# A change to a kernel

A Trainium2 kernel in raw Bass. Each change is traced through the code before it is run; then its result is given, and at the end why.

## The inputs

From the reference program:

~~~python
D_MODEL = 1024
BATCH = 1
SEQ = 128
DEPTH = 2
DEC_BATCH = 1
DEC_SEQ = 512
PAST_LEN = 128
GRID_W = 64
EPS = 1e-6
ROPE_BASE = 10000.0
Q_BLOCK = 128
N_BRANCH = 4
BRANCH_W = D_MODEL // 4
NA_HEADS = 4
NA_HEAD_DIM = 64
NA_KH = 8
NA_KW = 16
MLA_HEADS = 4
MLA_NOPE = 64
MLA_ROPE = 32
MLA_V = 64
MLA_Q_RANK = 384
MLA_KV_RANK = 256
DF_HEADS = 4
DF_HD = 32
DF_V = 64
SSM_HEADS = 4
SSM_P = 64
SSM_GROUPS = 2
SSM_N = 64
SSM_CONV = 3
SSM_CHUNK = 128
SSM_CONV_DIM = SSM_HEADS * SSM_P + 2 * SSM_GROUPS * SSM_N
N_EXPERTS = 16
EXPERT_FF = 1024
CAP_FACTOR = 2
IN_WIDTHS = (NA_HEADS * NA_HEAD_DIM, NA_HEADS * NA_HEAD_DIM, NA_HEADS * NA_HEAD_DIM,
             MLA_Q_RANK, MLA_KV_RANK, MLA_ROPE,
             DF_HEADS * 2 * DF_HD, DF_HEADS * 2 * DF_HD, DF_HEADS * DF_V,
             SSM_HEADS * SSM_P, SSM_HEADS * SSM_P, SSM_GROUPS * SSM_N, SSM_GROUPS * SSM_N, 2 * SSM_HEADS,
             N_BRANCH * D_MODEL)
IN_WIDTH = sum(IN_WIDTHS)
~~~

The reference program's inputs, by name, type and shape:

~~~text
x_prompt: float32 [1, 128, 1024]
x_sample: float32 [1, 512, 1024]
cache_na_k: float32 [1, 2, 128, 4, 64]
cache_na_v: float32 [1, 2, 128, 4, 64]
cache_mla_ckv: float32 [1, 2, 128, 256]
cache_mla_krope: float32 [1, 2, 128, 32]
cache_df_k: float32 [1, 2, 128, 4, 2, 32]
cache_df_v: float32 [1, 2, 128, 4, 64]
state_ssm: float32 [1, 2, 2, 4, 64, 64]
c: float32 [1, 1024]
c_ctx: float32 [1024]
mod_w: float32 [2, 1024, 6144]
mod_b: float32 [2, 6144]
norm1_g: float32 [2, 1024]
norm2_g: float32 [2, 1024]
w_in: float32 [2, 1024, 7080]
na_rel_bias: float32 [2, 4, 15, 31]
mla_q_norm_g: float32 [2, 384]
mla_kv_norm_g: float32 [2, 256]
mla_w_uq: float32 [2, 384, 384]
mla_w_ukv: float32 [2, 256, 512]
df_lambda: float32 [2, 4, 32]
df_subln_g: float32 [2, 64]
ssm_conv_w: float32 [2, 3, 512]
ssm_conv_b: float32 [2, 512]
ssm_dt_bias: float32 [2, 2, 4]
ssm_a_log: float32 [2, 2, 4]
ssm_d: float32 [2, 4]
ssm_norm_g: float32 [2, 256]
w_branch: float32 [2, 4, 256, 1024]
w_out: float32 [2, 1024, 1024]
router_w: float32 [2, 1024, 16]
exp_w_gate: float32 [2, 16, 1024, 1024]
exp_w_up: float32 [2, 16, 1024, 1024]
exp_w_down: float32 [2, 16, 1024, 1024]
final_norm_g: float32 [1024]
~~~

## The kernel

This version passes the check below. Parts that the changes do not touch are left out, as marked.

~~~python
import math
from contextlib import ExitStack, contextmanager
import numpy as np
import concourse.bass as bass
from concourse import mybir
F32 = mybir.dt.float32
F32R = mybir.dt.float32r
ALU = mybir.AluOpType
ACT = mybir.ActivationFunctionType
AXX = mybir.AxisListType.X
P = 128
D = 1024
KD = D // P
SAMPLE, PROMPT, CTX = 512, 128, 128
T = SAMPLE + PROMPT
NT = T // P
# ... lines 17 to 19 left out
GRID_W = 64
# ... lines 21 to 26 left out
SLOTS = CAP_S + CAP_P
# ... lines 28 to 35 left out
class Count:
    def __init__(self, sem):
        self.sem, self.n = sem, 0
# ... lines 39 to 42 left out
    def link(self, eng, ins):
        self.mark(ins)
        eng.wait_ge(self.sem, self.n)
class Load:
    def __init__(self, sem):
        self.sem, self.n = sem, 0
# ... lines 49 to 58 left out
        def sem(name):
            s = own.enter_context(nc.semaphore(name))
            sems.append(s.num)
            return s
        def sb(name, shape, dt=F32):
            return own.enter_context(nc.sbuf_tensor(name, shape, dt))
# ... lines 65 to 75 left out
C_ID, C_LE, C_GE, C_ROT, C_BLK, C_ONE, C_SLOT, C_WIN = 0, 128, 256, 384, 512, 640, 768, 768 + SLOTS
C_COS = C_WIN + GRID_W
C_SIN = C_COS + SAMPLE
C_TOK = C_SIN + SAMPLE
C_PAIR = C_TOK + NT
C_END = C_PAIR + 2
# ... lines 82 to 94 left out
def build(nc, io):
    with ExitStack() as whole:
        def sb(name, shape, dt=F32):
            return whole.enter_context(nc.sbuf_tensor(name, shape, dt))
        g = {}
        g["ps"] = whole.enter_context(nc.psum_tensor("ps", [P, 8, 512], F32))
        g["cst"] = sb("cst", [P, C_END])
# ... lines 102 to 113 left out
        with nc.sbuf_tensor("mod_raw", MOD_RAW, F32) as place:
# ... lines 115 to 118 left out
        with nc.Fori(0, DEPTH) as layer:
# ... lines 120 to 125 left out
                tensor(heads, "sz", [P, 2, T])
                tensor(heads, "dtr", [P, NT, 8])
                with ExitStack() as attn:
                    tensor(attn, "kt", [P, K_N, KEYS])
                    tensor(attn, "qt", [P, 4, T])
                    tensor(attn, "v", [P, 6, 512])
                    tensor(attn, "cq", [P, 3, T])
                    projections(nc, io, g, layer)
                    in_weights.close()
                    tensor(branches, "br", [P, 4, 2, T], side="right")
                    for name, shape in (("qn", [P, 2, T]), ("qr", [P, T]), ("kn", [P, 2, KEYS]), ("mv", [P, 6, 256]),
                                        ("bias", [P, HEADS, 16, GRID_W])):
                        tensor(attn, name, shape)
                    latent_heads(nc, io, g, layer)
                    attention(nc, io, g, layer)
                tensor(branches, "merge_raw", MERGE_RAW, side="right")
                ssm(nc, io, g, layer)
                heads.close()
                merge(nc, io, g, layer)
            norm(nc, g, "n2", g["gs2"], g["mod"][:, 24:32, :])
            with ExitStack() as moe:
                tensor(moe, "expert_raw", EXPERT_RAW)
                tensor(moe, "rows", [SLOTS, NE], mybir.dt.uint32)
                tensor(moe, "weight", [SLOTS, NE])
                with ExitStack() as route:
                    for name, shape in (("htok", [P, NT, D]), ("pos", [P, NT, NE]), ("aff", [P, NT, NE])):
                        tensor(route, name, shape)
                    router(nc, io, g, layer)
                    choose(nc, io, g)
                experts(nc, io, g, layer)
            add_experts(nc, io, g, layer)
        with nc.sbuf_tensor("mod_raw_last", MOD_RAW, F32):
            finish(nc, io, g)
MOD_RAW = [P, 4, KD, 512]
IN_RAW, MERGE_RAW, EXPERT_RAW = [P, 2, KD, 2 * P + 4], [P, 2, KD + 2, 2 * P], [P, 4, KD, 512]
FEATURE_UNITS = FEATURE_CHUNKS // 2
def load_mod(sp, io, g, layer, n):
    src = io["mod_w"][bass.ds(layer, 1)] if not isinstance(layer, int) else io["mod_w"][layer:layer + 1]
    sp.dma_start(g["mod_raw"][:, n % 4], src.rearrange("l (k p) n -> p (l k) n", p=P)[:, :, n * 512:(n + 1) * 512]).then_inc(
        g["mod_raw_loaded"][n % 4], 16)
def in_unit(i):
    return (i * 2 * P, 2 * P) if i < FEATURE_UNITS else (M_V + (i - FEATURE_UNITS) * IN_RAW[3], IN_RAW[3])
def load_in(sp, io, g, layer, i):
    c, n = in_unit(i)
    sp.dma_start(g["in_raw"][:, i % 2, :, 0:n], layer_row(io["w_mix"], layer).rearrange("(k p) n -> p k n", p=P)[:, :, c:c + n]).then_inc(
        g["in_raw_loaded"][i % 2], 16)
GATE_UNITS, OUT_UNITS = 4 * KD // 2, KD // 2
def merge_loads(i):
    return 32 if i < GATE_UNITS else 16
def load_merge(sp, io, g, layer, i):
    raw, loaded, W = g["merge_raw"][:, i % 2], g["merge_raw_loaded"][i % 2], MERGE_RAW[3]
    if i < GATE_UNITS:
        w_gate = layer_row(io["w_in"], layer)[:, O_GATE:IN_W].rearrange("(k p) n -> p k n", p=P)
        n, c = divmod(i * W, D)
        sp.dma_start(raw[:, 0:KD], w_gate[:, :, i * W:(i + 1) * W]).then_inc(loaded, 16)
        w_branch = layer_row(io["w_branch"], layer).rearrange("n (k p) d -> n p k d", p=P)
        sp.dma_start(raw[:, KD:KD + 2], w_branch[n][:, :, c:c + W]).then_inc(loaded, 16)
    else:
        c = (i - GATE_UNITS) * W
        sp.dma_start(raw[:, 0:KD], layer_row(io["w_out"], layer).rearrange("(k p) n -> p k n", p=P)[:, :, c:c + W]).then_inc(loaded, 16)
EXPERT_UNITS = 6
def load_expert(sp, io, g, layer, e, matrix, half, slot):
    src = io[("exp_w_gate", "exp_w_up", "exp_w_down")[matrix]][bass.ds(layer, 1)]
    src = src[:, e:e + 1] if isinstance(e, int) else src[:, bass.ds(e, 1)]
    columns = slice(half * 512, (half + 1) * 512)
    sp.dma_start(g["expert_raw"][:, slot], src.rearrange("l e (k p) n -> p (l e k) n", p=P)[:, :, columns]).then_inc(
        g["expert_raw_loaded"][slot], 16)
def begin(nc, io, g):
    with stage(nc) as (block, sem, sb):
        sb("mod_raw_begin", MOD_RAW)
        start_loads = Load(sem("start_loads"))
        @block.sync
        def _(sp):
            start_loads.start(sp, g["cst"][:], io["cst"])
            start_loads.start(sp, g["x"][:], io["x"])
            start_loads.start(sp, g["cond"][:], io["cond"])
            start_loads.start(sp, g["fin"][:], io["fin"])
            for n in range(MOD_RAW[1]):
                load_mod(sp, io, g, 0, n)
            sp.wait_ge(start_loads.sem, start_loads.total)
# ... lines 206 to 280 stand in the diff
                                         vec[:, V_MODB:V_MODB + 48].unsqueeze(2).broadcast_to([P, 48, 2]), ALU.add))
            for gs, first, gain in ((g["gs1"], 8, V_N1), (g["gs2"], 32, V_N2)):
                silu.mark(v.scalar_tensor_tensor(
                    out=gs[:], in0=mod[:, first:first + 8, :], scalar=1.0,
                    in1=vec[:, gain:gain + 8].unsqueeze(2).broadcast_to([P, KD, 2]), op0=ALU.add, op1=ALU.mult))
def norm(nc, g, name, gain, shift, fetch=None, store=None):
    ps, x, h, cst = g["ps"], g["x"], g["h"], g["cst"]
    with stage(nc) as (block, sem, sb):
        sq = sb(name + "_sq", [P, 4, T])
        ms = sb(name + "_ms", [P, T])
        root = sb(name + "_root", [P, T])
        rstd = sb(name + "_rstd", [P, T])
        xn = sb(name + "_xn", [P, 4, T])
        sq_ready, sq_used, ms_ready, root_ready, rstd_ready, xn_ready, h_ready = (
            sem(name + s) for s in ("_sq_ready", "_sq_used", "_ms_ready", "_root_ready", "_rstd_ready", "_xn_ready", "_h_ready"))
        h_prompt_ready, stored = sem(name + "_h_prompt_ready"), sem(name + "_stored")
        @block.sync
        def _(sp):
            if fetch:
                fetch(sp)
            if store is not None:
                for k in range(KD):
                    sp.wait_ge(h_ready, k + 1)
                    sp.dma_start(store[:, k], h[:, k]).then_inc(stored, 16)
                sp.wait_ge(stored, 16 * KD)
        @block.scalar
        def _(act):
            for k in range(KD):
                if k >= 4:
                    act.wait_ge(sq_used, k - 3)
                act.activation(sq[:, k % 4], x[:, k], ACT.Square).then_inc(sq_ready, 1)
            act.wait_ge(ms_ready, 1)
            act.activation(root[:], ms[:], ACT.Sqrt).then_inc(root_ready, 1)
            if shift is not None:
                for k in range(KD):
                    act.wait_ge(xn_ready, k + 1)
                    act.activation(h[:, k, 0:SAMPLE], xn[:, k % 4, 0:SAMPLE], ACT.Identity,
                                   bias=shift[:, k, 0:1], scale=gain[:, k, 0:1]).then_inc(h_ready, 1)
        @block.gpsimd
        def _(pool):
            if shift is not None:
                for k in range(KD):
                    pool.wait_ge(xn_ready, k + 1)
                    pool.tensor_scalar(h[:, k, SAMPLE:T], xn[:, k % 4, SAMPLE:T], gain[:, k, 1:2], shift[:, k, 1:2],
                                       ALU.mult, ALU.add).then_inc(h_prompt_ready, 1)
        @block.tensor
        def _(pe):
            for k in range(KD):
                pe.wait_ge(sq_ready, k + 1)
                pe.matmul(ps[:, 0, :], cst[:, C_ONE:C_ONE + P], sq[:, k % 4, 0:SAMPLE], start=(k == 0), stop=(k == KD - 1))
                pe.matmul(ps[:, 1, 0:PROMPT], cst[:, C_ONE:C_ONE + P], sq[:, k % 4, SAMPLE:T],
                          start=(k == 0), stop=(k == KD - 1)).then_inc(sq_used, 1)
        @block.vector
        def _(v):
            v.wait_ge(sq_used, KD)
            v.tensor_scalar(ms[:], ps[:, 0:2].rearrange("p a b -> p (a b)")[:, 0:T], 1.0 / D, EPS, ALU.mult, ALU.add).then_inc(ms_ready, 1)
            v.wait_ge(root_ready, 1)
            v.reciprocal(rstd[:], root[:]).then_inc(rstd_ready, 1)
            v.wait_ge(rstd_ready, 1)
            for k in range(KD):
                if shift is None:
                    v.scalar_tensor_tensor(out=h[:, k], in0=x[:, k], scalar=gain[:, k:k + 1], in1=rstd[:],
                                           op0=ALU.mult, op1=ALU.mult).then_inc(h_ready, 1)
                else:
                    if k >= 4:
                        v.wait_ge(h_ready, k - 3)
                        v.wait_ge(h_prompt_ready, k - 3)
                    v.tensor_tensor(xn[:, k % 4], x[:, k], rstd[:], ALU.mult).then_inc(xn_ready, 1)
def projections(nc, io, g, layer):
    ps, h = g["ps"], g["h"]
    kt, qt, v_sb, sx, sz = g["kt"], g["qt"], g["v"], g["sx"], g["sz"]
    raw, raw_loaded = g["in_raw"], g["in_raw_loaded"]
    RAW, SPLIT, WV = 2, 2, IN_RAW[3]
    NU = FEATURE_UNITS + 2
    HALF = T // 2
    HALVES = ((0, HALF, 0), (HALF, T, 1))
    def key(c):
        return [(kt[:, c, 0:HALF], 0, HALF, 0), (kt[:, c, HALF:SAMPLE], HALF, SAMPLE, 1), (kt[:, c, OWN_P:KEYS], SAMPLE, T, 1)]
    def conv(c):
        return [(sx[:, c, SX_S:SX_S + HALF], 0, HALF, 0), (sx[:, c, SX_S + HALF:SX_S + SAMPLE], HALF, SAMPLE, 1),
# ... lines 361 to 369 left out
    with stage(nc) as (block, sem, sb):
        whi = sb("in_w_hi", [P, SPLIT, KD, WV], F32R)
        wlo = sb("in_w_lo", [P, SPLIT, KD, WV], F32R)
        h_hi = sb("in_h_hi", [P, KD, T], F32R)
        h_lo = sb("in_h_lo", [P, KD, T], F32R)
        h_hi_ready, h_lo_ready, w_hi_ready, w_lo_ready, ctx_loaded, chunk_done, copied_v, copied_a, pads = (
# ... lines 376 to 379 left out
        def _(sp):
            ctx.start(sp, kt[:, :, SAMPLE:OWN_P], layer_row(io["ctx_k"], layer))
            ctx.start(sp, v_sb[:, 4, :], layer_row(io["ctx_v"], layer))
            for i in range(RAW, NU):
                sp.wait_ge(w_lo_ready, i - RAW + 1)
# ... lines 385 to 387 left out
        def _(pe):
# ... lines 389 to 391 left out
            for i in range(FEATURE_CHUNKS):
                s, b = (i // 2) % SPLIT, 2 * (i % 4)
                cols = slice((i % 2) * P, (i % 2 + 1) * P)
                if i % 2 == 0:
                    pe.wait_ge(w_lo_ready, i // 2 + 1)
                free_pair(i)
                for k in range(KD):
                    if i == 0:
                        pe.wait_ge(h_lo_ready, k + 1)
                    for a, z, o in HALVES:
                        dst = ps[:, b + o, 0:HALF]
                        pe.matmul(dst, whi[:, s, k, cols], h_hi[:, k, a:z], start=(k == 0), stop=False)
                        pe.matmul(dst, whi[:, s, k, cols], h_lo[:, k, a:z], start=False, stop=False)
                        last = pe.matmul(dst, wlo[:, s, k, cols], h_hi[:, k, a:z], start=False, stop=(k == KD - 1))
                last.then_inc(chunk_done, 1)
            pe.wait_ge(w_lo_ready, NU)
            for t in range(NT):
# ... lines 409 to 412 left out
                for k in range(KD):
                    for o in range(2):
                        s, dst = (FEATURE_UNITS + o) % SPLIT, ps[:, b + o, 0:WV]
                        pe.matmul(dst, h_hi[:, k, toks], whi[:, s, k, :], start=(k == 0), stop=False)
                        pe.matmul(dst, h_hi[:, k, toks], wlo[:, s, k, :], start=False, stop=False)
                        last = pe.matmul(dst, h_lo[:, k, toks], whi[:, s, k, :], start=False, stop=(k == KD - 1))
# ... lines 419 to 440 left out
        def _(v):
            def split_lo(i):
                v.wait_ge(w_hi_ready, i + 1)
                n = width(i)
                v.tensor_tensor(wlo[:, i % SPLIT, :, 0:n], raw[:, i % RAW, :, 0:n],
                                whi[:, i % SPLIT, :, 0:n].bitcast(F32), ALU.subtract).then_inc(w_lo_ready, 1)
            split_lo(0)
            for k in range(KD):
                v.wait_ge(h_hi_ready, k + 1)
                v.tensor_tensor(h_lo[:, k], h[:, k], h_hi[:, k].bitcast(F32), ALU.subtract).then_inc(h_lo_ready, 1)
# ... lines 451 to 453 left out
        def _(act):
            def split_hi(i):
                act.wait_ge(raw_loaded[i % RAW], layer * (16 * NU // RAW) + 16 * (i // RAW + 1))
# ... lines 457 to 459 left out
                act.activation(whi[:, i % SPLIT, :, 0:n], raw[:, i % RAW, :, 0:n], ACT.Copy).then_inc(w_hi_ready, 1)
            split_hi(0)
            for k in range(KD):
                act.activation(h_hi[:, k], h[:, k], ACT.Copy).then_inc(h_hi_ready, 1)
            split_hi(1)
            copy_out(act, 1, lambda o, i: act.activation(o, i, ACT.Copy), copied_a, split_hi)
# ... lines 466 to 470 left out
def latent_heads(nc, io, g, layer):
    ps, cst, vec, kt, qt, cq = g["ps"], g["cst"], g["vec"], g["kt"], g["qt"], g["cq"]
    qn, qr, kn, mv = g["qn"], g["qr"], g["kn"], g["mv"]
    SPLIT = ((0, SAMPLE, 0), (SAMPLE, T, OWN_P))
    def pair(b, n=T):
        return ps[:, b:b + 2].rearrange("p a b -> p (a b)")[:, 0:n]
    with stage(nc) as (block, sem, sb):
# ... lines 478 to 484 left out
        sq_ready, sums_done, ms_ready, root_ready, out_done = (
# ... lines 486 to 514 left out
        def _(pool):
            pool.wait_ge(bias_loaded, 16)
            flat = g["bias"][:].rearrange("p a b c -> p (a b) c")
            pool.tensor_tensor(flat, flat, cst[:, C_WIN:C_WIN + GRID_W].unsqueeze(1).broadcast_to([P, HEADS * 16, GRID_W]),
                               ALU.add).then_inc(bias_ready, 1)
        @block.scalar
        def _(act):
# ... lines 522 to 529 left out
            for i in range(NU):
                act.wait_ge(up_done, i + 1)
                for dst, a, z in units[i][0]:
                    act.activation(dst, pair(2 * (i % 3), z), ACT.Copy).then_inc(up_copied, 1)
        @block.tensor
        def _(pe):
            def turn_rotary(r):
                if r >= 2:
                    pe.wait_ge(rotated, 3 * (r - 2) + 2)
                pe.matmul(ps[:, 6 + r % 2, :], cst[:, C_ROT:C_ROT + P], rots[r], start=True, stop=True).then_inc(turned, 1)
# ... lines 540 to 542 left out
            for b, chunks in ((0, (0, 1, 2)), (2, (3, 4))):
                for a, z, bank in ((0, SAMPLE, b), (SAMPLE, T, b + 1)):
                    for c in chunks:
                        last = pe.matmul(ps[:, bank, 0:z - a], cst[:, C_ONE:C_ONE + P], sq[:, c, a:z],
                                         start=(c == chunks[0]), stop=(c == chunks[-1]))
            last.then_inc(sums_done, 1)
# ... lines 549 to 567 left out
        def _(v):
            def rotate(r):
# ... lines 570 to 573 left out
                v.tensor_tensor(xc[:, r % 2], buf, cst[:, C_COS:C_COS + SAMPLE], ALU.mult).then_inc(rotated, 1)
                v.tensor_tensor(xs[:, r % 2], ps[:, 6 + r % 2, :], cst[:, C_SIN:C_SIN + SAMPLE], ALU.mult).then_inc(rotated, 1)
# ... lines 576 to 579 left out
            v.wait_ge(sums_done, 1)
# ... lines 581 to 584 left out
            normed.link(v, v.reciprocal(rstd[:, 0], rstd[:, 0]))
# ... lines 586 to 588 left out
            normed.link(v, v.reciprocal(rstd[:, 1], rstd[:, 1]))
# ... lines 590 to 596 left out
def attention(nc, io, g, layer):
    ps, cst, vec, kt, qt, br = g["ps"], g["cst"], g["vec"], g["kt"], g["qt"], g["br"]
# ... lines 599 to 649 left out
    with stage(nc) as (block, sem, sb):
# ... lines 651 to 669 left out
        def _(pe):
# ... lines 671 to 689 left out
            def turn(u):
# ... lines 691 to 693 left out
                for b in range(length(u) // P):
                    last = pe.transpose(ps[:, 4:6].rearrange("p a b -> p (a b)")[:, b * P:(b + 1) * P],
                                        prob[:, u % 4, b * P:(b + 1) * P], cst[:, C_ID:C_ID + P])
# ... lines 697 to 719 left out
        def _(act):
# ... lines 721 to 734 left out
            def copy_turned(u):
# ... lines 736 to 740 left out
                act.activation(pt[:, o % 4, 0:n], ps[:, 4:6].rearrange("p a b -> p (a b)")[:, 0:n],
                               ACT.Copy).then_inc(turned_copied, 1)
# ... lines 743 to 751 left out
        def _(v):
            lam = vec[:, V_LAM:V_LAM + 128].rearrange("p (a b d) -> p a b d", a=2, b=2)
            chain.link(v, v.tensor_tensor(lp[:], lam[:, :, 0, :], lam[:, :, 1, :], ALU.mult))
            v.tensor_reduce(ls[:], lp[:], AXX, ALU.add).then_inc(lam_sum_ready, 1)
            v.wait_ge(lam_exp_ready, 1)
            chain.link(v, v.tensor_tensor(ld[:], le[:, 1:2], le[:, 0:1], ALU.subtract))
            chain.link(v, v.tensor_tensor(neglam[:], ld[:], vec[:, V_LI:V_LI + 1], ALU.subtract))
# ... lines 759 to 769 left out
            def maximum(u):
# ... lines 771 to 779 left out
                chain.link(v, v.tensor_reduce(mx[:, u % 4:u % 4 + 1], src, AXX, ALU.max))
                v.tensor_scalar(nm[:, u % 4:u % 4 + 1], mx[:, u % 4:u % 4 + 1], -1.0 if x["biased"] else -x["scale"],
                                None, ALU.mult).then_inc(neg_max_ready, 1)
            def normalise(u):
# ... lines 784 to 786 left out
                chain.link(v, v.reciprocal(r, rowsum[:, u % 4:u % 4 + 1]))
                if x["comp"] == 1:
                    chain.link(v, v.tensor_tensor(r, r, neglam[:, 0:1], ALU.mult))
# ... lines 790 to 794 left out
            def copy_out(p):
                rows = out_rows(p)
                x = units[ends(p)[0]]
                v.wait_ge(pair_out_done, p + 1)
                v.tensor_copy(br[rows, x["branch"], x["hd"] // 2, x["t"] * P:(x["t"] + 1) * P],
                              ps[rows, out_bank(p), 0:P]).then_inc(pair_out_copied, 1)
# ... lines 801 to 811 left out
def ssm(nc, io, g, layer):
    ps, cst, vec, sx, sz, br = g["ps"], g["cst"], g["vec"], g["sx"], g["sz"], g["br"]
# ... lines 814 to 816 left out
    with stage(nc) as (block, sem, sb):
# ... lines 818 to 865 left out
        def _(act):
# ... lines 867 to 877 left out
            for t in range(NT):
                act.wait_ge(tok_turned, t + 1)
                act.activation(xtok[:, t, :], ps[:, t % 2, 0:384], ACT.Copy).then_inc(tok_copied, 1)
            def repeat(s):
# ... lines 882 to 884 left out
                act.activation(arep[:, s % 2], a8[:, t, 4 * dr:4 * dr + 4].unsqueeze(2).broadcast_to([P, 4, P]),
                               ACT.Copy).then_inc(rep_ready, 1)
# ... lines 887 to 917 left out
        def _(pe):
            pe.wait_ge(df_sq_ready, 1)
            for c in range(2):
                pe.matmul(ps[:, 4 + 2 * c, :], cst[:, C_BLK:C_BLK + P], dsq[:, c, 0:SAMPLE], start=True, stop=True)
                last = pe.matmul(ps[:, 5, c * PROMPT:(c + 1) * PROMPT], cst[:, C_BLK:C_BLK + P], dsq[:, c, SAMPLE:T], start=True, stop=True)
            last.then_inc(df_sums_done, 1)
            pe.wait_ge(conv_silu, 1)
            for t in range(NT):
                if t >= 2:
                    pe.wait_ge(tok_copied, t - 1)
                for c in range(3):
                    last = pe.transpose(ps[:, t % 2, c * P:(c + 1) * P], xc[:, c, pcol(t):pcol(t) + P], cst[:, C_ID:C_ID + P])
                last.then_inc(tok_turned, 1)
            pe.wait_ge(a_ready, 1)
            for dr, tri in ((0, C_LE), (1, C_GE)):
                last = pe.matmul(ps[:, 2, 20 * dr:20 * dr + 20].rearrange("p (a b) -> p a b", a=NT), cst[:, tri:tri + P],
# ... lines 934 to 945 left out
            def decays(s):
# ... lines 947 to 950 left out
                for hd in range(4):
                    last = pe.matmul(along(s)[:, hd, :], arep[:, s % 2, hd, :], cst[:, tri:tri + P], start=True, stop=True)
# ... lines 953 to 972 left out
            for a, z, bank in ((0, SAMPLE, 0), (SAMPLE, T, 1)):
                for c in range(2):
                    last = pe.matmul(ps[:, bank, 0:z - a], cst[:, C_ONE:C_ONE + P], ysq[:, c, a:z], start=(c == 0), stop=(c == 1))
            last.then_inc(ysum_done, 1)
        @block.vector
        def _(v):
            link = lambda ins: chain.link(v, ins)
            link(v.tensor_tensor(dtu[:], g["dtr"][:], vec[:, V_DTB:V_DTB + 8].unsqueeze(1).broadcast_to([P, NT, 8]), ALU.add))
            link(v.tensor_scalar(dtn[:], dtu[:], -1.0, None, ALU.mult))
            v.tensor_tensor(dtn[:], dtu[:], dtn[:], ALU.min).then_inc(dt_arg, 1)
            for c in range(4):
# ... lines 984 to 989 left out
                link(v.tensor_scalar(xc[:, c], sx[:, c, 0:CW], w[0], vec[:, V_CB + c:V_CB + c + 1], ALU.mult, ALU.add))
                link(v.scalar_tensor_tensor(out=xc[:, c], in0=sx[:, c, 1:1 + CW], scalar=w[1], in1=xc[:, c], op0=ALU.mult, op1=ALU.add))
                ins = v.scalar_tensor_tensor(out=xc[:, c], in0=sx[:, c, 2:2 + CW], scalar=w[2], in1=xc[:, c], op0=ALU.mult, op1=ALU.add)
# ... lines 993 to 998 left out
            def scale_df(c):
                link(v.reciprocal(drstd[:, c], drstd[:, c]))
# ... lines 1001 to 1003 left out
            link(v.tensor_scalar(sub[:], vec[:, V_SUB:V_SUB + 1], vec[:, V_LI + 1:V_LI + 2], None, ALU.mult))
            scale_df(0)
            v.wait_ge(conv_tanh, 1)
            link(v.tensor_scalar(th[:], th[:], 0.5, 0.5, ALU.mult, ALU.add))
            v.tensor_tensor(xc[:], xc[:], th[:], ALU.mult).then_inc(conv_silu, 1)
            v.wait_ge(dt_ln, 1)
            link(v.scalar_tensor_tensor(out=dt[:], in0=dtu[:], scalar=0.0, in1=dtl[:], op0=ALU.max, op1=ALU.add))
# ... lines 1011 to 1013 left out
            link(v.tensor_scalar(thz[:], thz[:], 0.5, 0.5, ALU.mult, ALU.add))
            link(v.tensor_tensor(sz[:], sz[:], thz[:], ALU.mult))
# ... lines 1016 to 1024 left out
            for t in range(NT):
                v.wait_ge(bc_done, t + 1)
                for dr, tri in ((0, C_LE), (1, C_GE)):
                    last = v.tensor_tensor(gm[:, t, dr], ps[:, bc_banks(t)[0]:bc_banks(t)[1] + 1, 0:P],
                                           cst[:, tri:tri + P].unsqueeze(1).broadcast_to([P, 2, P]), ALU.mult)
                last.then_inc(bc_read, 1)
            link(v.memset(state[:, 1], 0.0))
# ... lines 1032 to 1043 left out
            def mixing(s):
# ... lines 1045 to 1047 left out
                link(v.tensor_tensor(we[:, h], we[:, h], dt[:, t, 4 * dr:4 * dr + 4], ALU.mult))
# ... lines 1049 to 1055 left out
            def update(s):
# ... lines 1057 to 1063 left out
                for gr in range(2):
                    lo = 64 * gr
                    for m in range(2):
                        hd = 2 * gr + m
                        st = state[lo:lo + 64, t // 4, dr, m, :]
                        ins = v.scalar_tensor_tensor(out=st, in0=st, scalar=e0[lo:lo + 64, s % 3, hd, lc:lc + 1],
# ... lines 1070 to 1086 left out
            link(v.reciprocal(yroot, yroot))
# ... lines 1088 to 1090 left out
def merge(nc, io, g, layer):
    ps, x, h, br, mod = g["ps"], g["x"], g["h"], g["br"], g["mod"]
    raw, raw_loaded = g["merge_raw"], g["merge_raw_loaded"]
    RAW, SPLIT, PER = 2, 2, 2
    NU = GATE_UNITS + OUT_UNITS
    chunks = [(n, d) for n in range(4) for d in range(KD)]
    NC = len(chunks)
# ... lines 1098 to 1104 left out
    with stage(nc) as (block, sem, sb):
        whi = sb("merge_w_hi", [P, SPLIT, KD + 2, P], F32R)
        wlo = sb("merge_w_lo", [P, SPLIT, KD + 2, P], F32R)
# ... lines 1108 to 1115 left out
        (h_hi_ready, h_lo_ready, br_hi_ready, br_lo_ready, w_hi_ready, w_lo_ready, added, mix_hi_ready, mix_lo_ready,
         gate_done, proj_done, tanh_done, gated, out_done, x_added) = (
            sem("merge_" + n) for n in (
                "h_hi_ready", "h_lo_ready", "br_hi_ready", "br_lo_ready", "w_hi_ready", "w_lo_ready", "added", "mix_hi_ready",
                "mix_lo_ready", "gate_done", "proj_done", "tanh_done", "gated", "out_done", "x_added"))
        chain = Count(sem("merge_vector_chain"))
        total = sum(merge_loads(i) for i in range(0, NU, RAW))
        loaded = [sum(merge_loads(b) for b in range(i % RAW, i + 1, RAW)) for i in range(NU)]
        assert total == loaded[-1] == loaded[-2]
        def chunk_weights(split, c):
            rows = KD + 2 if c < NC else KD
            return split[:, c % SPLIT, 0:rows], raw[:, c // PER % RAW, 0:rows, (c % PER) * P:(c % PER + 1) * P]
# ... lines 1128 to 1130 left out
        def _(sp):
            for i in range(RAW, NU):
                sp.wait_ge(w_lo_ready, PER * (i - RAW + 1))
                load_merge(sp, io, g, layer, i)
        @block.tensor
        def _(pe):
# ... lines 1137 to 1140 left out
            for u, (n, d) in enumerate(chunks):
                s = u % SPLIT
                pe.wait_ge(w_lo_ready, u + 1)
                if u >= 2:
                    pe.wait_ge(tanh_done, u - 1)
                for k in range(KD):
                    if u == 0:
                        pe.wait_ge(h_lo_ready, k + 1)
                    for a, z, o in HALVES:
                        last = product(ps[:, 2 * (u % 2) + o, 0:z - a], h_hi[:, k, a:z], h_lo[:, k, a:z],
                                       whi[:, s, k, :], wlo[:, s, k, :], k == 0, k == KD - 1)
# ... lines 1152 to 1156 left out
                for k in range(2):
                    for a, z, o in HALVES:
                        last = product(ps[:, 4 + 2 * (u % 2) + o, 0:z - a], bm_hi[:, 2 * n + k, a:z], bm_lo[:, 2 * n + k, a:z],
                                       whi[:, s, KD + k, :], wlo[:, s, KD + k, :], k == 0, k == 1)
                last.then_inc(proj_done, 1)
            for d in range(KD):
                s = (NC + d) % SPLIT
                pe.wait_ge(w_lo_ready, NC + d + 1)
# ... lines 1165 to 1168 left out
                else:
                    pe.wait_ge(tanh_done, NC - 1 + d)
                for k in range(KD):
                    if d == 0:
                        pe.wait_ge(mix_lo_ready, k + 1)
                    for a, z, o in HALVES:
                        last = product(ps[:, 2 * (d % 4) + o, 0:z - a], bm_hi[:, mix_slot(k), a:z], bm_lo[:, mix_slot(k), a:z],
                                       whi[:, s, k, :], wlo[:, s, k, :], k == 0, k == KD - 1)
                last.then_inc(out_done, 1)
        @block.scalar
        def _(act):
            def split_hi(c):
                act.wait_ge(raw_loaded[c // PER % RAW], layer * total + loaded[c // PER])
# ... lines 1182 to 1186 left out
                hi, src = chunk_weights(whi, c)
                act.activation(hi, src, ACT.Copy).then_inc(w_hi_ready, 1)
            def mix_split_hi(d):
# ... lines 1190 to 1192 left out
                act.activation(bm_hi[:, mix_slot(d)], mix[:, d], ACT.Copy).then_inc(mix_hi_ready, 1)
            split_hi(0)
            for k in range(KD):
                act.activation(h_hi[:, k], h[:, k], ACT.Copy).then_inc(h_hi_ready, 1)
            for k in range(KD):
                act.activation(bm_hi[:, k], flat_br[:, k], ACT.Copy).then_inc(br_hi_ready, 1)
            split_hi(1)
            for u, (n, d) in enumerate(chunks):
# ... lines 1201 to 1205 left out
                act.activation(halves(th[:, u % 3]), pair(2 * (u % 2)), ACT.Tanh, scale=0.5).then_inc(tanh_done, 1)
# ... lines 1207 to 1213 left out
        def _(v):
            def split_lo(c):
                v.wait_ge(w_hi_ready, c + 1)
                (lo, src), (hi, _) = chunk_weights(wlo, c), chunk_weights(whi, c)
                v.tensor_tensor(lo, src, hi.bitcast(F32), ALU.subtract).then_inc(w_lo_ready, 1)
            def mix_split_lo(d):
                v.wait_ge(mix_hi_ready, d + 1)
                v.tensor_tensor(bm_lo[:, mix_slot(d)], mix[:, d], bm_hi[:, mix_slot(d)].bitcast(F32), ALU.subtract).then_inc(mix_lo_ready, 1)
            chain.mark(v.tensor_scalar(half_gate[:], mod[:, 16:16 + KD, :], 0.5, None, ALU.mult))
            split_lo(0)
            for k in range(KD):
                v.wait_ge(h_hi_ready, k + 1)
                v.tensor_tensor(h_lo[:, k], h[:, k], h_hi[:, k].bitcast(F32), ALU.subtract).then_inc(h_lo_ready, 1)
            for k in range(KD):
                v.wait_ge(br_hi_ready, k + 1)
                v.tensor_tensor(bm_lo[:, k], flat_br[:, k], bm_hi[:, k].bitcast(F32), ALU.subtract).then_inc(br_lo_ready, 1)
            split_lo(1)
            for u, (n, d) in enumerate(chunks):
                v.wait_ge(tanh_done, u + 1)
# ... lines 1233 to 1251 left out
def router(nc, io, g, layer):
    ps, cst, h, htok, pos, aff = g["ps"], g["cst"], g["h"], g["htok"], g["pos"], g["aff"]
    with stage(nc) as (block, sem, sb):
# ... lines 1255 to 1267 left out
        rw_loaded, rows_done, rows_copied, logits_done, tok_turned, tok_copied, arg_ready, exp_done, aff_ready, aff_turned, slot_ready, slot_turned = (
            sem("router_" + n) for n in ("w_loaded", "rows_done", "rows_copied", "logits_done", "tok_turned", "tok_copied", "arg_ready", "exp_done",
# ... lines 1270 to 1290 left out
        def _(pe):
# ... lines 1292 to 1295 left out
            last.then_inc(rows_done, 1)
            for t in range(NT):
                if t == 1:
                    pe.wait_ge(rows_copied, 1)
                    for tt in range(NT):
                        last = pe.transpose(ps[:, 6, NE * tt:NE * tt + NE], logit_rows[:, tt * P:(tt + 1) * P], cst[0:NE, C_ID:C_ID + NE])
# ... lines 1302 to 1304 left out
                for k in range(KD):
                    last = pe.transpose(ps[:, 2 * (t % 2) + k // 4, (k % 4) * P:(k % 4 + 1) * P],
                                        h[:, k, t * P:(t + 1) * P], cst[:, C_ID:C_ID + P])
                last.then_inc(tok_turned, 1)
                if t == 1:
                    pe.wait_ge(aff_ready, 1)
                    for tt in range(NT):
                        last = pe.transpose(ps[0:NE, 4 + tt // 4, (tt % 4) * P:(tt % 4 + 1) * P], aff[:, tt, 0:NE], cst[:, C_ID:C_ID + P])
                    last.then_inc(aff_turned, 1)
            pe.wait_ge(slot_ready, 1)
            for t in range(NT):
                last = pe.transpose(ps[:, 7, NE * t:NE * t + NE], slot[:, t * P:(t + 1) * P], cst[0:NE, C_ID:C_ID + NE])
            last.then_inc(slot_turned, 1)
        @block.scalar
        def _(act):
            act.wait_ge(arg_ready, 1)
            act.activation(e[:], e[:], ACT.Exp).then_inc(exp_done, 1)
            for t in range(NT):
                act.wait_ge(tok_turned, t + 1)
                act.activation(htok[:, t, :], ps[:, 2 * (t % 2):2 * (t % 2) + 2].rearrange("p a b -> p (a b)"),
                               ACT.Copy).then_inc(tok_copied, 1)
        @block.vector
        def _(v):
            link = lambda ins: chain.link(v, ins)
            logits = ps[:, 6, 0:NT * NE].rearrange("p (a b) -> p a b", a=NT)
            chain.mark(v.memset(ones[:], 1.0))
            v.wait_ge(rows_done, 1)
            v.tensor_copy(logit_rows[:], ps[0:NE, 4:6].rearrange("p a b -> p (a b)")[:, 0:T]).then_inc(rows_copied, 1)
            v.wait_ge(logits_done, 1)
            link(v.tensor_reduce(mx[:], logits, AXX, ALU.max))
            v.tensor_tensor(e[:], logits, mx[:].unsqueeze(2).broadcast_to([P, NT, NE]), ALU.subtract).then_inc(arg_ready, 1)
            v.wait_ge(exp_done, 1)
            link(v.tensor_reduce(su[:], e[:], AXX, ALU.add))
            link(v.reciprocal(rc[:], su[:]))
            v.tensor_tensor(aff[:, :, 0:NE], e[:], rc[:].unsqueeze(2).broadcast_to([P, NT, NE]), ALU.mult).then_inc(aff_ready, 1)
            v.wait_ge(aff_turned, 1)
            link(v.tensor_copy(left[:], ps[0:NE, 4:6].rearrange("p a b -> p (a b)")[:, 0:T]))
            for a, z, cap, off in ((0, SAMPLE, CAP_S, 0.0), (SAMPLE, T, CAP_P, float(CAP_S))):
                for _r in range(cap // 8):
                    link(v.max(out=top[:], in_=left[:, a:z]))
                    link(v.match_replace(out=left[:, a:z], in_to_replace=top[:], in_values=left[:, a:z], imm_value=-1.0))
                link(v.tensor_scalar(chosen[:, a:z], left[:, a:z], 0.0, None, ALU.is_lt))
                link(v.tensor_tensor_scan(cum[:, a:z], ones[:, a:z], chosen[:, a:z], 0.0, ALU.mult, ALU.add))
                link(v.scalar_tensor_tensor(out=slot[:, a:z], in0=cum[:, a:z], scalar=off, in1=chosen[:, a:z],
# ... lines 1349 to 1352 left out
class LoopCount:
    def __init__(self, sem, i, per, base=0):
        self.sem, self.i, self.per, self.base, self.n = sem, i, per, base, 0
# ... lines 1356 to 1358 left out
    def link(self, eng, ins):
        self.mark(ins)
        eng.wait_ge(self.sem, self.i * self.per + (self.base + self.n))
def choose(nc, io, g):
    ps, cst, htok, pos, aff = g["ps"], g["cst"], g["htok"], g["pos"], g["aff"]
    rows, weight = g["rows"], g["weight"]
    with stage(nc) as (block, sem, sb):
        info = sb("tok_info", [P, NT, NE, 4], F32R)
        pick = sb("pick", [P, 4, NT, SLOTS], F32R)
        info_ready, pick_ready, picked, slots_done = (
            sem("choose_" + n) for n in ("info_ready", "pick_ready", "picked", "slots_done"))
        @block.vector
        def _(v):
            v.tensor_copy(info[:, :, :, 0], cst[:, C_TOK:C_TOK + NT].unsqueeze(2).broadcast_to([P, NT, NE]))
            v.tensor_copy(info[:, :, :, 3], cst[:, C_TOK:C_TOK + NT].unsqueeze(2).broadcast_to([P, NT, NE]))
            v.tensor_copy(info[:, :, :, 1], aff[:, :, 0:NE]).then_inc(info_ready, 1)
            v.wait_ge(info_ready, 1)
            v.tensor_tensor(info[:, :, :, 2], aff[:, :, 0:NE], info[:, :, :, 1].bitcast(F32), ALU.subtract).then_inc(info_ready, 1)
            for e in range(NE):
                if e >= 4:
                    v.wait_ge(picked, e - 3)
                v.tensor_tensor(pick[:, e % 4], cst[:, C_SLOT:C_SLOT + SLOTS].unsqueeze(1).broadcast_to([P, NT, SLOTS]),
                                pos[:, :, e:e + 1].broadcast_to([P, NT, SLOTS]), ALU.is_equal).then_inc(pick_ready, 1)
            v.wait_ge(picked, NE)
            found = ps[0:SLOTS, 0, 0:4 * NE].rearrange("p (a b) -> p a b", b=4)
            v.tensor_copy(rows[:], found[:, :, 0])
            v.tensor_reduce(weight[:], found[:, :, 1:3], AXX, ALU.add).then_inc(slots_done, 1)
        @block.tensor
        def _(pe):
            pe.wait_ge(info_ready, 2)
            for e in range(NE):
# ... lines 1390 to 1393 left out
                last.then_inc(picked, 1)
def experts(nc, io, g, layer):
    ps, cst, rows, weight = (g[n] for n in ("ps", "cst", "rows", "weight"))
    RAW, SPLIT, KH = EXPERT_RAW[1], 4, KD // 2
# ... lines 1398 to 1400 left out
    raw, raw_loaded = g["expert_raw"], g["expert_raw_loaded"]
# ... lines 1402 to 1409 left out
    with stage(nc) as (block, sem, sb):
        whi = sb("w_hi", [P, SPLIT, KH, 512], F32R)
        wlo = sb("w_lo", [P, SPLIT, KH, 512], F32R)
# ... lines 1413 to 1433 left out
        def _(sp):
            def load(e, matrix, half, slot):
                load_expert(sp, io, g, layer, e, matrix, half, slot)
            def expert(e, q, j, before_last, last_one):
                if last_one:
                    return
                for u in range(UNITS):
                    sp.wait_ge(lo_ready, halves(e, u + 1))
                    slot = part(j, u) % RAW
# ... lines 1443 to 1455 left out
        def _(pool):
            def gather(e):
                pool.indirect_dma_start(out=xe[:, e % 2, :], out_offset=None, in_=io["tok_rows"],
                                        in_offset=bass.IndirectOffsetOnAxis(rows[:, e:e + 1], 0)).then_inc(xe_loaded[e % 2], 16)
# ... lines 1460 to 1462 left out
            for e in range(NE):
# ... lines 1464 to 1467 left out
                pool.indirect_dma_start(out=io["sum_rows"], out_offset=bass.IndirectOffsetOnAxis(rows[:, e:e + 1], 0),
# ... lines 1469 to 1472 left out
        def _(pe):
            def turn_tokens(q, j):
                pe.wait_ge(xe_loaded[j], layer * (8 * NE) + (q * 16 + 16))
                for k in range(KD):
                    last = pe.transpose(ps[:, 4 + k // 4, (k % 4) * SLOTS:(k % 4 + 1) * SLOTS], xe[:, j, k * P:(k + 1) * P],
                                        cst[0:SLOTS, C_ID:C_ID + SLOTS])
                last.then_inc(xe_turned, 1)
            def unit(e, j, u, bank, hi, lo):
                for kh in range(2):
                    s = (2 * part(j, u) + kh) % SPLIT
                    pe.wait_ge(lo_ready, halves(e, u) + (kh + 1))
                    for k in range(KH * kh, KH * kh + KH):
                        w = k % KH
                        pe.matmul(ps[0:SLOTS, bank, :], hi[:, k, :], whi[:, s, w, :], start=(k == 0), stop=False)
                        pe.matmul(ps[0:SLOTS, bank, :], hi[:, k, :], wlo[:, s, w, :], start=False, stop=False)
                        last = pe.matmul(ps[0:SLOTS, bank, :], lo[:, k, :], whi[:, s, w, :], start=False, stop=(k == KD - 1))
                    last.then_inc(split_free, 1)
            def turn_hidden(e):
                pe.wait_ge(hid_ready, e + 1)
                pe.wait_ge(ye_ready, e + 1)
                for k in range(KD):
                    last = pe.transpose(ps[:, 6 + k // 4, (k % 4) * SLOTS:(k % 4 + 1) * SLOTS], hid[:, k * P:(k + 1) * P],
                                        cst[0:SLOTS, C_ID:C_ID + SLOTS])
# ... lines 1496 to 1520 left out
        def _(act):
            def split_hi(e, q, j, u):
                i = part(j, u)
                act.wait_ge(raw_loaded[i % RAW], layer * (16 * NE * UNITS // RAW) + (q * (16 * 2 * UNITS // RAW) + 16 * (i // RAW + 1)))
                for kh in range(2):
                    act.wait_ge(split_free, halves(e, u) + (kh + 1))
                    act.activation(whi[:, (2 * i + kh) % SPLIT], raw[:, i % RAW, KH * kh:KH * kh + KH], ACT.Copy).then_inc(hi_ready, 1)
            def tokens_hi(nth, j):
                act.wait_ge(xe_turned, nth)
                act.activation(xhi[:, j].rearrange("p (a b) c -> p a (b c)", a=2), turned(4), ACT.Copy).then_inc(xhi_ready, 1)
# ... lines 1531 to 1533 left out
            def expert(e, q, j, before_last, last_one):
# ... lines 1535 to 1539 left out
                act.activation(hhi[:].rearrange("p (a b) c -> p a (b c)", a=2), turned(6), ACT.Copy).then_inc(hhi_ready, 1)
# ... lines 1541 to 1550 left out
                act.activation(ye[:, j, :], pair(6, SLOTS, D), ACT.Copy, scale=weight[:, bass.ds(e, 1)] if not isinstance(e, int)
# ... lines 1552 to 1564 left out
        def _(v):
            def split_lo(e, j, u):
                i = part(j, u)
                for kh in range(2):
                    s = (2 * i + kh) % SPLIT
                    v.wait_ge(hi_ready, halves(e, u) + (kh + 1))
                    v.tensor_tensor(wlo[:, s], raw[:, i % RAW, KH * kh:KH * kh + KH], whi[:, s].bitcast(F32),
                                    ALU.subtract).then_inc(lo_ready, 1)
            def tokens_lo(nth, j):
                v.wait_ge(xhi_ready, nth)
                v.tensor_tensor(xlo[:, j].rearrange("p (a b) c -> p a (b c)", a=2), turned(4),
                                xhi[:, j].bitcast(F32).rearrange("p (a b) c -> p a (b c)", a=2), ALU.subtract).then_inc(xlo_ready, 1)
# ... lines 1577 to 1579 left out
            def expert(e, q, j, before_last, last_one):
# ... lines 1581 to 1590 left out
                v.tensor_tensor(hlo[:].rearrange("p (a b) c -> p a (b c)", a=2), turned(6),
                                hhi[:].bitcast(F32).rearrange("p (a b) c -> p a (b c)", a=2), ALU.subtract).then_inc(hlo_ready, 1)
# ... lines 1593 to 1610 left out
def add_experts(nc, io, g, layer):
    ps, cst, x, mod = g["ps"], g["cst"], g["x"], g["mod"]
    with stage(nc) as (block, sem, sb):
        sb("mod_raw_end", MOD_RAW)
# ... lines 1615 to 1618 left out
        def _(sp):
            for t in range(NT):
                sp.dma_start(tok[:, t, :], io["sum_rows"][t * P:(t + 1) * P, :]).then_inc(loaded[t], 16)
            for n in range(MOD_RAW[1]):
                load_mod(sp, io, g, (layer + 1) % DEPTH, n)
        @block.tensor
        def _(pe):
            for t in range(NT):
# ... lines 1627 to 1629 left out
                for k in range(KD):
                    last = pe.transpose(ps[:, 2 * (t % 4) + k // 4, (k % 4) * P:(k % 4 + 1) * P],
                                        tok[:, t, k * P:(k + 1) * P], cst[:, C_ID:C_ID + P])
# ... lines 1633 to 1643 left out
def finish(nc, io, g):
    def wait_mod(sp):
        for n in range(MOD_RAW[1]):
            sp.wait_ge(g["mod_raw_loaded"][n], 16 * (DEPTH * 3 + 1))
    norm(nc, g, "nf", g["fin"], None, fetch=wait_mod, store=io["y"])
def constants():
    c = np.zeros((P, C_END), np.float32)
    i, j = np.arange(P)[:, None], np.arange(P)[None, :]
    c[:, C_ID:C_ID + P] = i == j
# ... lines 1653 to 1665 left out
    at = np.where(f[:, None] < quarter, (tok // GRID_W)[None, :], (tok % GRID_W)[None, :]).astype(np.float32)
    angle = at * inv[f % quarter][:, None]
    c[:, C_COS:C_COS + SAMPLE] = np.cos(angle)
    c[:, C_SIN:C_SIN + SAMPLE] = np.sin(angle)
    c[:, C_PAIR:C_PAIR + 2] = i % 2 == j[:, 0:2]
    c[:, C_TOK:C_TOK + NT] = np.arange(NT)[None, :] * P + np.arange(P)[:, None]
    return c
def lay_out(a):
# ... lines 1674 to 1681 left out
    o = {"cst": constants()}
# ... lines 1683 to 1702 left out
    rows = []
    for i in range(L):
        rows.append(np.concatenate([
            feat(a["cache_na_k"][0, i].reshape(CTX, 256), 2), feat(a["cache_df_k"][0, i].reshape(CTX, 256), 2),
            feat(a["cache_mla_ckv"][0, i], 2), feat(np.tile(a["cache_mla_krope"][0, i], (1, 4)), 1)], axis=1))
    o["ctx_k"] = np.stack(rows)
# ... lines 1709 to 1744 left out
~~~

## The check

Each version is built for the chip and then run in the instruction-level simulator with its race detector on. The run must end, and the outputs must be finite and agree with the reference within bounds. A version can fail by a data race, a semaphore race, a deadlock, NaN or inf, wrong values, a read of memory that it has not written, or a refusal by the build. The simulator fills memory that was never written with NaN and refuses most reads of bytes that still belong to an earlier tile.

## Change 1, to the kernel above

~~~diff
--- before.py
+++ after.py
@@ -206,75 +206,57 @@
 def modulation(nc, io, g, layer):
     ps, vec, mod, cst = g["ps"], g["vec"], g["mod"], g["cst"]
     raw, raw_loaded = g["mod_raw"], g["mod_raw_loaded"]
-    NCH, RAW, SPLIT, KH = 12, MOD_RAW[1], 4, KD // 2
+    NCH, RAW, GROUPS_N = 12, MOD_RAW[1], 4
     with stage(nc) as (block, sem, sb):
         sb("mod_raw_place", MOD_RAW)
-        whi = sb("mod_w_hi", [P, SPLIT, KH, 512], F32R)
-        wlo = sb("mod_w_lo", [P, SPLIT, KH, 512], F32R)
         th = sb("mod_tanh", [P, KD, 2])
         th2 = sb("mod_tanh_gated", [P, KD, 2])
         sc = sb("mod_sc", [P, KD, 2])
-        scs = sb("mod_sc_split", [P, KD, 4], F32R)
-        rows = sb("mod_rows", [4, NCH * 512])
+        rows = sb("mod_rows", [P, NCH, P])
         vec_loaded = sem("vec_loaded")
-        w_hi_ready, w_lo_ready, half_done, tanh_done, rows_done, cols_done = (
-            sem(n) for n in ("mod_w_hi_ready", "mod_w_lo_ready", "mod_half_done", "mod_tanh_done", "mod_rows_done", "mod_cols_done"))
+        sums_done, tanh_done, rows_done, cols_done = (
+            sem(n) for n in ("mod_sums_done", "mod_tanh_done", "mod_rows_done", "mod_cols_done"))
         silu = Count(sem("mod_silu"))
         @block.sync
         def _(sp):
             sp.dma_start(vec[:], layer_row(io["vec"], layer)).then_inc(vec_loaded, 16)
             for n in range(RAW, NCH):
-                sp.wait_ge(w_lo_ready, 2 * (n - RAW + 1))
+                sp.wait_ge(sums_done, n - RAW + 1)
                 load_mod(sp, io, g, layer, n)
         @block.scalar
         def _(act):
             act.activation(th[:], g["cond"][:], ACT.Tanh, scale=0.5).then_inc(tanh_done, 1)
-            for n in range(NCH):
-                act.wait_ge(raw_loaded[n % RAW], layer * (16 * NCH // RAW) + 16 * (n // RAW + 1))
-                for i in (2 * n, 2 * n + 1):
-                    if i >= SPLIT:
-                        act.wait_ge(half_done, i - SPLIT + 1)
-                    act.activation(whi[:, i % SPLIT], raw[:, n % RAW, KH * (i % 2):KH * (i % 2 + 1)], ACT.Copy).then_inc(w_hi_ready, 1)
         @block.tensor
         def _(pe):
-            pe.wait_ge(silu.sem, 4)
+            pe.wait_ge(silu.sem, 3)
             def columns(n):
                 pe.wait_ge(rows_done, n + 1)
-                for j in range(4 * n, 4 * n + 4):
-                    last = pe.matmul(ps[:, 7, 2 * j:2 * j + 2], rows[:, j * P:(j + 1) * P], cst[0:4, C_PAIR:C_PAIR + 2],
-                                     start=True, stop=True)
+                for j in range(GROUPS_N):
+                    at = 2 * (GROUPS_N * n + j)
+                    last = pe.matmul(ps[:, 7, at:at + 2], rows[32 * j:32 * j + 2, n, :],
+                                     cst[32 * j:32 * j + 2, C_ID + 32 * j:C_ID + 32 * j + 2], start=True, stop=True)
                 last.then_inc(cols_done, 1)
             for n in range(NCH):
-                if n >= 4:
-                    pe.wait_ge(rows_done, n - 3)
-                for i in (2 * n, 2 * n + 1):
-                    pe.wait_ge(w_lo_ready, i + 1)
-                    for kk in range(KH):
-                        k = KH * (i % 2) + kk
-                        pe.matmul(ps[0:4, n % 4, :], scs[:, k, :], whi[:, i % SPLIT, kk, :], start=(k == 0), stop=False)
-                        last = pe.matmul(ps[0:4, n % 4, :], scs[:, k, :], wlo[:, i % SPLIT, kk, :], start=False, stop=(k == KD - 1))
-                    last.then_inc(half_done, 1)
+                pe.wait_ge(raw_loaded[n % RAW], layer * (16 * NCH // RAW) + 16 * (n // RAW + 1))
+                if n >= 2:
+                    pe.wait_ge(rows_done, n - 1)
+                for k in range(KD):
+                    for j in range(GROUPS_N):
+                        last = pe.matmul(ps[32 * j:32 * j + 2, n % 2, 0:P], sc[:, k, :], raw[:, n % RAW, k, j * P:(j + 1) * P],
+                                         start=(k == 0), stop=(k == KD - 1))
+                last.then_inc(sums_done, 1)
                 if n >= 1:
                     columns(n - 1)
             columns(NCH - 1)
         @block.vector
         def _(v):
+            silu.link(v, v.memset(ps[:, 0:2, 0:P], 0.0))
             v.wait_ge(tanh_done, 1)
             silu.link(v, v.scalar_tensor_tensor(out=th2[:], in0=th[:], scalar=1.0, in1=g["cond"][:], op0=ALU.add, op1=ALU.mult))
             silu.link(v, v.tensor_scalar(sc[:], th2[:], 0.5, None, ALU.mult))
-            silu.link(v, v.tensor_copy(scs[:, :, 0:2], sc[:]))
-            silu.link(v, v.tensor_tensor(scs[:, :, 2:4], sc[:], scs[:, :, 0:2].bitcast(F32), ALU.subtract))
-            def copy_rows(n):
-                v.wait_ge(half_done, 2 * n + 2)
-                v.tensor_copy(rows[:, n * 512:(n + 1) * 512], ps[0:4, n % 4, :]).then_inc(rows_done, 1)
             for n in range(NCH):
-                for i in (2 * n, 2 * n + 1):
-                    v.wait_ge(w_hi_ready, i + 1)
-                    v.tensor_tensor(wlo[:, i % SPLIT], raw[:, n % RAW, KH * (i % 2):KH * (i % 2 + 1)],
-                                    whi[:, i % SPLIT].bitcast(F32), ALU.subtract).then_inc(w_lo_ready, 1)
-                if n >= 1:
-                    copy_rows(n - 1)
-            copy_rows(NCH - 1)
+                v.wait_ge(sums_done, n + 1)
+                v.tensor_copy(rows[:, n, :], ps[:, n % 2, 0:P]).then_inc(rows_done, 1)
             v.wait_ge(cols_done, NCH)
             v.wait_ge(vec_loaded, 16)
             silu.link(v, v.tensor_tensor(mod[:], ps[:, 7, 0:96].rearrange("p (a b) -> p a b", b=2),
~~~

### Trace

1. The diff is one hunk, all inside `modulation`.
 - Constants: `SPLIT` and `KH` go, `GROUPS_N = 4` comes.
 - Buffers: `whi`, `wlo`, `scs` go; `rows` becomes `[P, 12, 128]` fp32.
 - Semaphores: `w_hi_ready`, `w_lo_ready`, `half_done` go; `sums_done` comes.
 - Sync: reloads of `raw` wait on `sums_done`.
 - Scalar: the split loop goes; only the Tanh stays.
 - Tensor: first wait is `silu.sem >= 3`; sums go to `ps[32j:32j+2, n % 2, 0:P]`; `columns` reads `rows[32j:32j+2, n, :]` and a 2×2 block of the identity, and writes bank 7.
 - Vector: a memset of `ps[:, 0:2, 0:P]` is added; each copy moves all 128 partitions of bank `n % 2`.

2. Count of `silu`. Vector links the memset (1), `th2` (2) and `sc` (3). `pe.wait_ge(silu.sem, 3)` is met by the write of `sc`. The memset is complete before that, since `link` makes Vector wait on its increment. The body of `mark` is left out. Three links match the constant 3.

3. Memset. VectorE writes fp32 to PSUM, a legal writer and dtype. Can a matmul touch banks 0 and 1 meanwhile? The first matmul stands behind the wait for 3, so no. Accesses from the previous stage depend on the end of `stage`, whose lines are left out. The memset covers exactly what `tensor_copy(rows[:, n, :], ps[:, n % 2, 0:P])` reads, so partitions 2–31, 34–63 and so on are written zeros.

4. Reuse of `raw`. The removed scalar loop held the `raw_loaded` wait; it now stands on Tensor, the only remaining reader of `raw`, with the same expression. Layer 0: n=0 slot 0 waits 16; n=4 slot 0 waits 32; n=11 slot 3 waits 48. Layer 1 adds 16·12/4 = 48: three loads per slot per layer, agreeing with `16 * (DEPTH * 3 + 1)` in `finish`. Sync loads n=4 after `sums_done >= 1`, n=11 after `sums_done >= 8`, which is chunk 7, the earlier user of slot 3. The increment sits on the last matmul of the chunk, and the Trainium skill, "TensorE: Matmul & The Clock Gate", states that matmuls start and end in program order. Each slot has one load in flight on its own semaphore. The overwrite is ordered.

5. Reuse of banks 0 and 1. Chunk n writes bank `n % 2`. n=2 waits `rows_done >= 1`, the copy of chunk 0 out of bank 0; n=7 waits 6, the copy of chunk 5; n=11 waits 10, the copy of chunk 9. The copy of n waits `sums_done >= n + 1`. While Vector reads bank `n % 2`, Tensor writes the other bank or bank 7. No cross-engine overlap here.

6. Cycle test. Tensor order: sums 0, sums 1, `columns(0)` needing `rows_done >= 1`, sums 2, and on to `columns(11)` needing 12. Each copy needs only its own sums. `cols_done` reaches 12, which `v.wait_ge(cols_done, NCH)` asks for. Every wait can be met.

7. Accumulation of the sums. Four groups are open in one bank, interleaved over k, each with `start=(k == 0)`. Does the start of j=1 clear the bits of j=0? The Trainium skill, "PSUM — Partial Sum Buffer", states that a first matmul clears its bank only on the 32-partition quadrants it writes, and that groups in different quadrants are independent. Outputs start at partitions 0, 32, 64, 96 with M=2, one quadrant each. All four use the full 128 contraction rows and differ only in column tile, and column tiles may share a bank. Shapes: `sc[:, k, :]` is [128, 2], the moving operand [128, 128], the output [2, 128]. The sums are sound.

8. Values of `columns`. The stationary operand is `rows[32j:32j+2, n, :]`, K=2, M=128; the moving one is `cst` rows 32j..32j+1, columns 32j..32j+1 of `i == j`, a 2×2 identity starting on the same partition. The output at `at = 2(4n + j)` is feature chunk 4n+j: n=0 gives 0, 2, 4, 6; n=11, j=3 gives 94, ending at 96, which matches `ps[:, 7, 0:96]`. Weight column `n*512 + j*128` is the old chunk `4n + j`. Each matmul has start and stop and nothing accumulates, so clearing bits harms no data. The arithmetic equals the old result in plain fp32.

9. Row tiles in `columns`. The operands start at SBUF partitions 0, 32, 64, 96 for j = 0..3, and the start partition of the operands selects the row tile. Before the change all four started at partition 0 (`rows[:, ...]` on 4 partitions, `cst[0:4, ...]`), a single row tile. Now four row tiles write `ps[:, 7, at:at + 2]`, all 128 partitions, hence every quadrant of bank 7. Does anything separate them? Inside `for j in range(GROUPS_N)` there is no wait, and only `last` increments a semaphore. Matmuls in distinct row groups run at the same time, starting a few nanoseconds apart; program order of start and end does not stop them overlapping. The PSUM page named in step 7 states that different row tiles may not access one bank at the same time, that software has to order them, and that two such writes into one bank and quadrant were measured to collide, with silently wrong sums at 1–2 columns. These outputs have 2 columns, and disjoint columns do not help, as the conflict is per bank and quadrant. In `columns(0)`, j=0 (row tile 0, columns 0:2) and j=1 (row tile 32, columns 2:4) are unordered writes to bank 7. This is a PSUM bank conflict.

10. Remaining places. Starts at 0, 32, 64, 96 are the permitted tile positions, and operand and output starts match them; fp32 operands are legal. SBUF use falls: 16 KiB of splits go, and `rows` shrinks from 24,576 to 6,144 bytes per partition. `rows[:, n]` is written once and read after `rows_done >= n + 1`. Vector reads bank 7 only after `cols_done >= 12`.

11. Weighing. Semaphores, slot reuse, written memory and values close in steps 2–8. The fault of step 9 is in the program on every schedule and is met at the first `columns(0)` of layer 0, after sums 0 and 1. The printed lines show no ground for an earlier refusal. The forecast is a failure by a PSUM bank conflict between row tiles in bank 7, counted as a data race.

Verdict before the run: it fails with a data race (chance of passing: 30 in 100).

### Result

The version failed with a data race.

~~~text
PsumBankConflict: PSUM bank conflict (core 0): PE WRITE(ps) and the earlier PE WRITE(ps) both use PSUM bank 7, partitions 0-31, and nothing orders them: the earlier instruction is PE instruction #65 and engine PE is only synchronized with PE instructions through #32. PSUM collision: two Tensor Engine matmuls from different row tiles (stationary operands at SBUF partitions 0 and 32, tiling mode 32x128) write the same PSUM bank quadrant (partitions 0-127 and 0-127) without ordering. The PE array runs different row tiles of one tiling mode concurrently; on trn2 this is NRT error 1004 (PSUM_COLLISION) at 4 or more fp32 columns per matmul and silently wrong sums at 1-2 columns.
Prior Instruction I-237 :  PE Matmult wait:S[mod_rows_done]>=1 out=[dt.float32@ps_set+3584:[[4096, 128], [1, 2]]] in=[dt.float32@cst_set:[[1943, 2], [1, 2]], dt.float32@mod_rows_set:[[1536, 2], [1, 128]]] start_tensor_calc=True stop_tensor_calc=True tile_size=(32, 128) tile_position=(0, 0) 
Current Instruction I-238 :  PE Matmult out=[dt.float32@ps_set+3586:[[4096, 128], [1, 2]]] in=[dt.float32@cst_set+62208:[[1943, 2], [1, 2]], dt.float32@mod_rows_set+49152:[[1536, 2], [1, 128]]] start_tensor_calc=True stop_tensor_calc=True tile_size=(32, 128) tile_position=(32, 0) 
~~~

## Trying a fix

Step 9 found this fault. I-237 is PE #65, the first matmul of `columns(0)` after 2 x 32 sums; I-238 is the j=1 matmul. They start at SBUF partitions 0 and 32 and write bank 7. One row tile must serve all four j.

~~~diff
--- before.py
+++ after.py
@@ -234,6 +234,6 @@
                 for j in range(GROUPS_N):
                     at = 2 * (GROUPS_N * n + j)
-                    last = pe.matmul(ps[:, 7, at:at + 2], rows[32 * j:32 * j + 2, n, :],
-                                     cst[32 * j:32 * j + 2, C_ID + 32 * j:C_ID + 32 * j + 2], start=True, stop=True)
+                    last = pe.matmul(ps[:, 7, at:at + 2], rows[:, n, :],
+                                     cst[:, C_ID + 32 * j:C_ID + 32 * j + 2], start=True, stop=True)
                 last.then_inc(cols_done, 1)
             for n in range(NCH):
~~~

All matmuls of `columns` now use the full 128 rows, one row tile in queue order. Identity columns 32j and 32j+1 pick the same two rows as before. The other rows enter with weight zero, so they must be finite: the memset wrote them and the copy moves all 128 partitions. No count or buffer size changes. What remains is a hidden fault, in the values or in left-out lines; a pass is likely. Chance of passing: 90 in 100.

The patched version passed the check.

The run confirms that the conflict is gone and that the values agree with the reference; the patched version was not run on a chip. The patch cures the fault: all four matmuls of `columns` share one row tile, and no wait is added. It gives up the overlap of the row tiles and the two-row contraction, so the values now also depend on the other partitions of `rows` being finite, which the memset's zeros ensure. The code shows no other place to mend.

## Why change 1 failed

The rule that decides the case is in the message and in the Trainium skill, "PSUM — Partial Sum Buffer": row tiles of one tiling mode run concurrently and may not write one bank quadrant unordered, whatever the columns. Before the change, all four matmuls read `rows[:, ...]` and `cst[0:4, ...]` from partition 0, a single row tile. A chip would be harmed too: the page reports silently wrong sums at 1–2 columns, and these outputs have 2.

The trace in hindsight. Step 9 decided it and named the reported pair. One number in step 10 is false: `whi` and `wlo` each held 4·4·512 four-byte elements, 32 KiB per partition, so 64 KiB of splits go, not 16 KiB; SBUF use still falls and the verdict is not affected. Steps 2 and 3 rested on left-out lines (the body of `mark`, the end of `stage`). The patched version keeps the wait for 3, the memset, the `raw` and bank reuse waits and the four groups in one bank, so the deciding parts of steps 2 to 7 hold in the simulator. The failing run stopped before the values of step 8 were compared; the patched version confirms the output columns and the choice of identity columns, with a contraction over 128 partitions in place of 2.

To carry over. When a change slices matmul operands so that they start at partitions 0, 32, 64, 96, list the bank and quadrants each output writes: different row tiles of one tiling mode writing one bank quadrant need a wait or an explicit drain between them, separate banks or quadrants, or operands that put the matmuls in one row tile, as in the patch; disjoint columns do not help.
